# A change to a kernel

A Trainium2 kernel in Tile for eight cores. Each change is traced through the code before it is run; then its result is given, and at the end why.

## The inputs

From the reference program:

~~~python
D_MODEL = 2048
BATCH = 1
SEQ = 256
DEPTH = 1
GRID_W = 64
MEM_LEN = 256
EPS = 1e-6
NA_HEADS = 8
NA_HEAD_DIM = 128
NA_WIDTH = NA_HEADS * NA_HEAD_DIM
NA_ROWS_MAX = 8
NA_COLS = 16
MLA_HEADS = 8
MLA_Q_RANK = 512
MLA_KV_RANK = 256
MLA_NOPE_DIM = 128
MLA_ROPE_DIM = 64
MLA_V_DIM = 128
MLA_QK_DIM = MLA_NOPE_DIM + MLA_ROPE_DIM
MLA_WIDTH = MLA_HEADS * MLA_V_DIM
ROPE_THETA = 10000.0
Q_BLOCK = 128
D_MIX = NA_WIDTH + MLA_WIDTH
IN_WIDTH = 3 * NA_WIDTH + MLA_Q_RANK + MLA_KV_RANK + MLA_ROPE_DIM
X_HEADS = 4
X_HEAD_DIM = D_MODEL // X_HEADS
D_FF = ((8 * D_MODEL + 3 * 256 - 1) // (3 * 256)) * 256
kernel_name = "hybrid_natten_mla_encoder"
_drawn_inputs = setup_float32
def setup_float32(seed: int = 0) -> dict:
    key = jax.random.key(0)
    ks = jax.random.split(key, 24)
    def dense(k, shape, fan_in):
        return jax.random.normal(k, shape, jnp.float32) * (fan_in ** -0.5)
    def gain(k, shape):
        return 1.0 + 0.02 * jax.random.normal(k, shape, jnp.float32)
    L = DEPTH
    return {
        "x": jax.random.normal(ks[0], (BATCH, SEQ, D_MODEL), jnp.float32),
        "mem": jax.random.normal(ks[1], (BATCH, MEM_LEN, D_MODEL), jnp.float32),
        "ln_mix": gain(ks[2], (L, D_MODEL)),
        "w_in": dense(ks[3], (L, D_MODEL, IN_WIDTH), D_MODEL),
        "q_norm": gain(ks[4], (L, MLA_Q_RANK)),
        "kv_norm": gain(ks[5], (L, MLA_KV_RANK)),
        "w_uq": dense(ks[6], (L, MLA_Q_RANK, MLA_HEADS * MLA_QK_DIM), MLA_Q_RANK),
        "w_ukv": dense(ks[7], (L, MLA_KV_RANK, MLA_HEADS * (MLA_NOPE_DIM + MLA_V_DIM)), MLA_KV_RANK),
        "na_rpb": 0.1 * jax.random.normal(ks[8], (L, NA_HEADS, 2 * NA_ROWS_MAX - 1, 2 * NA_COLS - 1), jnp.float32),
        "na_out_norm": gain(ks[9], (L, NA_WIDTH)),
        "mla_out_norm": gain(ks[10], (L, MLA_WIDTH)),
        "w_out": dense(ks[11], (L, D_MIX, D_MODEL), D_MIX),
        "ln_mem": gain(ks[12], (L, D_MODEL)),
        "mem_norm": gain(ks[13], (L, D_MODEL)),
        "w_xq": dense(ks[14], (L, D_MODEL, D_MODEL), D_MODEL),
        "w_xk": dense(ks[15], (L, D_MODEL, D_MODEL), D_MODEL),
        "w_xv": dense(ks[16], (L, D_MODEL, D_MODEL), D_MODEL),
        "w_xo": dense(ks[17], (L, D_MODEL, D_MODEL), D_MODEL),
        "ln_ffn": gain(ks[18], (L, D_MODEL)),
        "w_gate": dense(ks[19], (L, D_MODEL, D_FF), D_MODEL),
        "w_up": dense(ks[20], (L, D_MODEL, D_FF), D_MODEL),
        "w_down": dense(ks[21], (L, D_FF, D_MODEL), D_FF),
        "final_norm": gain(ks[22], (D_MODEL,)),
    }
def setup_float32(seed=0):
    import zlib
    import numpy as np
    out = dict(_drawn_inputs(seed))
    spreads = {}
    factors = {'q_norm': 5.442,
     'kv_norm': 3.457,
     'na_out_norm': 5.333,
     'mla_out_norm': 5.487,
     'ln_mem': 8.0,
     'mem_norm': 8.0,
     'ln_ffn': 5.115,
     'final_norm': 2.828}
    for name, (base, spread) in spreads.items():
        noise = np.random.default_rng([zlib.crc32(name.encode()), seed]).standard_normal(out[name].shape)
        drawn = base * np.exp(spread * noise) if base else spread * noise
        out[name] = __import__('jax').numpy.asarray(drawn.astype(out[name].dtype))
    for name, factor in factors.items():
        out[name] = (out[name] * factor).astype(out[name].dtype)
    return out
def setup_inputs():
    return {k: jnp.asarray(v).astype(jnp.bfloat16) for k, v in setup_float32(0).items()}
~~~

## The kernel

This version passes the check below. Parts that the changes do not touch are left out, as marked.

~~~python
import numpy as np
from concourse import mybir, bass
F16 = mybir.dt.float16
F32 = mybir.dt.float32
BF = mybir.dt.bfloat16
AF = mybir.ActivationFunctionType
OP = mybir.AluOpType
AX = mybir.AxisListType
ALL = ("core_a", "core_b", "hbm")
EPS = 1e-6
def input_shard_spec():
    col = (None, None, ALL)
    return {
        "w_uq": col, "w_ukv": col, "w_out": col,
        "w_xq": col, "w_xk": col, "w_xv": col, "w_xo": col,
        "w_gate": col, "w_up": col, "w_down": (None, ALL, None),
        "na_rpb": (None, ALL, None, None),
        "na_out_norm": (None, ALL), "mla_out_norm": (None, ALL),
        "ln_mem": (None, ALL), "ln_ffn": (None, ALL),
    }
def _tables():
    i = np.arange(128)
# ... lines 23 to 25 left out
    rope = np.concatenate([np.tile(cos, (4, 1)), np.tile(np.concatenate([sin, -sin], 0), (2, 1))], 1)
# ... lines 27 to 31 left out
    R, p = i // 16, i % 16
# ... lines 33 to 36 left out
    J = np.zeros((128, 128), np.float16)
# ... lines 38 to 51 left out
def _pack(d):
    off, o = {}, 0
    for k, v in d.items():
        off[k] = (o, v.shape[1])
        o += v.shape[1]
    return np.concatenate(list(d.values()), 1), off
def kernel(tc, ins, outs):
    nc = tc.nc
    V, A, T, S, Q = nc.vector, nc.scalar, nc.tensor, nc.sync, nc.gpsimd
    rope_np, s8_np, d16 = _tables()
    b16, o16 = _pack(d16)
    t_rope = nc.inline_tensor(rope_np, name="tabrope")
# ... lines 64 to 66 left out
    G = [list(range(8))]
    W = {k: v[0] for k, v in ins.items() if k != "final_norm"}
    out = outs[0][0]
    SYNC = mybir.DependencyInfo(mybir.DependencyClass.Sync, mybir.DependencyReason.DATA)
    DEPTH = 4
    ET = mybir.EngineType
    ENG = {ET.PE, ET.Activation, ET.DVE, ET.Pool, ET.SP}
    with tc.sbuf_pool(name="perm", bufs=1) as PP, tc.psum_pool(name="ps", bufs=8) as PSP:
        def psum():
            return PSP.tile([128, 512], F32, name="psb", tag="psb")
        cur = [PP]
        def sb(shape, dt, name, tag=None):
            return cur[0].tile(shape, dt, name=name, tag=tag or name)
        c_all = sb([128, 8, 2, 256], F16, "c_all")
# ... lines 81 to 92 left out
        v_all = sb([128, 8, 2, 256], F16, "v_all")
        shared = [c_all, ssc, *y_all[0], *y_all[1], *ssy[0], *ssy[1], *u1_all, *ss1, *s_all, *ss2, *x2r, v_all]
        NS = 40
        with tc.collective(replica_groups=G, shared_outs=[t[:] for t in shared], sems=NS) as cc, tc.manual_schedule(engines=ENG):
            sems = list(cc.sems)
            def xch(dst, src, kind, pat):
                sem = sems.pop(0)
                inc = cc.remote_dma_broadcast_einops(dst, src, remote_sem=sem, **{kind: pat})
                cc.wait_inc(sem, inc, acquire=[dst])
            stream = []
            def wload(dst, src):
                d = S.dma_start(out=dst, in_=src)
                if len(stream) >= DEPTH:
                    tc.add_manual_dep(d.ins, stream[-DEPTH].ins.name, SYNC, reason="bounded DMA queue")
                stream.append(d)
            def rows(ap):
                return ap.rearrange("(k p) c -> p k c", p=128)
            def wload_k(tile, src, step):
                v = rows(src)
                n = v.shape[1]
                for k in range(0, n, step):
                    wload(tile[:, k:k + step, :], v[:, k:k + step, :])
# ... lines 115 to 119 left out
            def D(n):
                o, w = o16[n]
                return k16[:, o:o + w]
            w_out = sb([128, 16, 256], BF, "w_out")
            w_xq = sb([128, 16, 256], BF, "w_xq")
# ... lines 125 to 131 left out
            kxT = sb([128, 2, 256], F16, "kxT")
            def rsqrt(dst, src, scale=1.0):
                n = dst.shape[0]
                A.activation(dst, src, AF.Ln, bias=epst[0:n, :], scale=scale)
                A.activation(dst, dst, AF.Exp, scale=-0.5)
            def rstd_bcast(parts, sel, name):
                ps = psum()
                n = 0
                for ssd in parts:
                    w = ssd.shape[1]
                    T.matmul(ps[:, n:n + w], k8[:, sel, :], ssd, start=True, stop=True)
                    n += w
                r = sb([128, n], F32, name)
                rsqrt(r[:], ps[:, 0:n])
                return r
            def softmax_a(ps, name, scale=None):
                nm = sb([128, 1], F32, name + "nm")
                p = sb([128, 256], F16, name + "p")
                rs = sb([128, 1], F32, name + "rs")
                V.reduce_max(nm[:], ps[:, 0:256], axis=AX.X, negate=True)
                if scale is None:
                    A.activation(p[:], ps[:, 0:256], AF.Exp, bias=nm[:], accum_out=rs[:])
                else:
                    V.tensor_tensor(nm[:], nm[:], scale, op=OP.mult)
                    A.activation(p[:], ps[:, 0:256], AF.Exp, bias=nm[:], scale=scale, accum_out=rs[:])
                V.reciprocal(rs[:], rs[:])
                dg = sb([128, 128], F16, name + "dg")
                V.tensor_scalar(dg[:], id16[:], rs[:], None, op0=OP.mult)
                return p, dg, name
            def softmax_b(h):
                p, dg, name = h
                pt = psum()
                pT = sb([128, 2, 128], F16, name + "pT")
                for kt in range(2):
                    T.matmul(pt[:, kt * 128:(kt + 1) * 128], p[:, kt * 128:(kt + 1) * 128], dg[:], start=True, stop=True)
                V.tensor_copy(pT[:].rearrange("p a b -> p (a b)"), pt[:, 0:256])
                return pT
            def ssq_a(src, name):
                t = sb(list(src.shape), BF, "sq" + name)
                A.activation(t[:], src, AF.Square)
                return t
            def ssq_b(t, name, dst):
                shp = list(t.shape)
                ps = psum()
                w = shp[-1]
                if len(shp) == 3:
                    for c in range(shp[1]):
                        T.matmul(ps[0:1, 0:w], onesb[:], t[:, c, :], start=(c == 0), stop=(c == shp[1] - 1))
                else:
                    T.matmul(ps[0:1, 0:w], onesb[:], t[:], start=True, stop=True)
                r = sb([1, w], F32, "ssr" + name)
                cp = V.tensor_copy(r[:], ps[0:1, 0:w])
                xch(dst[:], r[:], "repeat", "R p t -> S (R p) t")
                return cp
            with tc.sbuf_pool(name="early", bufs=1) as EP, tc.sbuf_pool(name="early2", bufs=1) as EQ:
                cur[0] = EP
                w_c = EP.tile([128, 16, 128], BF, name="w_c")
                w_qkv = EP.tile([128, 3, 16, 128], BF, name="w_qkv")
                w_uq = EP.tile([128, 4, 192], BF, name="w_uq")
                w_ukv = EP.tile([128, 2, 256], BF, name="w_ukv")
                rope_t = EP.tile([128, 2, 256], F32, name="rope_t")
                brev = EP.tile([128, 2, 256], BF, name="brev")
                x_sb = EP.tile([128, 2, 2048], BF, name="x_sb", tag="xin")
                jk = u1_all[0][:].rearrange("p a b c -> p (a b c)").bitcast(BF)[:, 0:1024]
                grow = EP.tile([16, 128], BF, name="grow")
                grow2 = EP.tile([32, 128], BF, name="grow2")
                jk2 = u1_all[1][:].rearrange("p a b c -> p (a b c)").bitcast(BF)[:, 0:1024]
                w_xv = EQ.tile([128, 16, 256], BF, name="w_xv")
                warm = w_xv[:].rearrange("p a b -> p (a b)")
                ones32 = EP.tile([128, 128], F32, name="ones32")
                A.dma_start(out=id16[:], in_=t_id[:, :])
                for q in range(2):
                    for h in range(2):
                        wload(x_sb[:, q, h * 1024:(h + 1) * 1024], W["x"][q * 128:(q + 1) * 128, h * 1024:(h + 1) * 1024])
                        if q + h == 0:
                            S.dma_start(out=grow[:], in_=W["ln_mix"].rearrange("(k p) -> k p", p=128))
# ... lines 208 to 213 left out
                def warm_pe(n):
                    ps = psum()
                    for _ in range(n):
                        T.matmul(ps[:], warm[:, 0:128], warm[:, 0:512], start=True, stop=True)
                warm_pe(6)
                r0 = 0
# ... lines 220 to 225 left out
                    r0 += v.shape[0]
                spid = S.partition_id()
                coff = 3072 + (spid - spid // 7) * 128 - (spid // 6) * 64
                coff = nc.s_assert_within(coff, 3072, 3776, skip_runtime_bounds_check_because="pid is in range(8)")
                wload_k(w_c, W["w_in"][:, bass.ds(coff, 128)], 4)
                S.dma_start(out=k8[:].rearrange("p a b -> p (a b)"), in_=t_s8[:, :])
                wload_k(w_qkv[:, 0], W["w_in"][:, bass.ds(spid * 128, 128)], 4)
                wload(w_uq[:], rows(W["w_uq"]))
                wload(w_ukv[:], rows(W["w_ukv"]))
                def gains(src, n, dst):
                    ps = psum()
                    T.matmul(ps[:, 0:n], src[:], id16[0:n, 0:n], start=True, stop=True)
                    V.tensor_copy(dst, ps[:, 0:n])
                def transp(src, q, goff, dst, acts, mid=None):
                    for kg in range(4):
                        ps = psum()
                        for k in range(4):
                            T.matmul(ps[:, k * 128:(k + 1) * 128], src[:, q, (kg * 4 + k) * 128:(kg * 4 + k + 1) * 128], id16[:], start=True, stop=True)
                        nv = 4 - acts[kg]
                        if nv:
                            V.tensor_tensor(dst[:, kg * 4:kg * 4 + nv, q * 128:(q + 1) * 128], ps[:, 0:nv * 128].rearrange("p (a b) -> p a b", a=nv),
                                            g32[:, goff + kg * 4:goff + kg * 4 + nv].unsqueeze(2).broadcast_to([128, nv, 128]), op=OP.mult)
                        if mid is not None:
                            mid(kg)
                        for k in range(nv, 4):
                            kk = kg * 4 + k
                            A.activation(dst[:, kk, q * 128:(q + 1) * 128], ps[:, k * 128:(k + 1) * 128], AF.Copy, scale=g32[:, goff + kk:goff + kk + 1])
                class Stats:
                    def __init__(self, src, name):
                        self.src, self.name = src, name
                        self.s4 = sb([128, 2, 2], F32, "s4" + name)
                        self.s2 = sb([128, 2], F32, "s2" + name)
                    def half(self, q, h, dve=False):
                        v = self.src[:, q, h * 1024:(h + 1) * 1024]
                        if dve:
                            V.scalar_tensor_tensor(jk2, v, 1.0, v, op0=OP.mult, op1=OP.mult, accum_out=self.s4[:, q, h:h + 1])
                        else:
                            A.activation(jk, v, AF.Square, accum_out=self.s4[:, q, h:h + 1])
                    def sums(self):
                        V.tensor_tensor(self.s2[:], self.s4[:, :, 0], self.s4[:, :, 1], op=OP.add)
                        self.ds = EP.tile([128, 2, 128], F32, name="ds" + self.name, tag="ds")
                        for q in range(2):
                            V.tensor_scalar(self.ds[:, q, :], id32[:], self.s2[:, q:q + 1], None, op0=OP.mult)
                    def finish(self):
                        ps = psum()
                        T.matmul(ps[:, 0:256], ones32[:], self.ds[:].rearrange("p a b -> p (a b)"), start=True, stop=True)
                        self.row = EP.tile([128, 256], F32, name="Rr" + self.name)
                        rsqrt(self.row[:], ps[:, 0:256], 1.0 / 2048)
                        rsqrt(self.s2[:], self.s2[:], 1.0 / 2048)
                gains(grow, 16, g32[:, 0:16])
                xT = EQ.tile([128, 16, 256], F16, name="xT", tag="xT")
                stx = Stats(x_sb, "x")
                for q in range(2):
                    transp(x_sb, q, 0, xT, (0, 0, 0, 0) if q == 0 else (0, 0, 0, 4), lambda kg, q=q: stx.half(q, kg // 2) if kg % 2 == 0 else None)
                    if q == 0:
                        V.tensor_copy(id32[:], id16[:])
                gains(grow2, 32, g32[:, 16:48])
                stx.sums()
                gc = sb([128, 1], F32, "gc")
                vpid = V.partition_id()
# ... lines 286 to 289 left out
                for k in range(16):
                    T.matmul(psc[:, 0:256], w_c[:, k, :], xT[:, k, :], start=(k == 0), stop=(k == 15))
                    if k == 11:
                        stx.finish()
                c32 = sb([128, 256], F32, "c32")
                V.tensor_tensor(c32[:], psc[:, 0:256], stx.row[:], op=OP.mult)
                c_snd = sb([128, 2, 256], F16, "c_snd")
                A.activation(c_snd[:, 0, :], c32[:], AF.Copy, scale=gc[:])
                V.scalar_tensor_tensor(c_snd[:, 1, :], c32[:], gc[:], c_snd[:, 0, :], op0=OP.mult, op1=OP.subtract)
                sqc = ssq_a(c32[:], "c")
                xch(c_all[:], c_snd[:], "repeat", "R p h t -> S p R h t")
                mem_sb = EP.tile([128, 2, 2048], BF, name="mem_sb", tag="xin")
                for q in range(2):
                    for h in range(2):
                        wload(mem_sb[:, q, h * 1024:(h + 1) * 1024], W["mem"][q * 128:(q + 1) * 128, h * 1024:(h + 1) * 1024])
                qT = sb([128, 256], F16, "qT")
                kT = sb([128, 256], F16, "kT")
                vn = sb([128, 2, 128], F16, "vn")
                ps = psum()
                for k in range(8):
                    T.matmul(ps[:, 0:256], w_qkv[:, 0, k, :], xT[:, k, :], start=(k == 0), stop=False)
                ssr = ssq_b(sqc, "c", ssc)
                for k in range(8, 16):
                    T.matmul(ps[:, 0:256], w_qkv[:, 0, k, :], xT[:, k, :], start=False, stop=(k == 15))
                V.scalar_tensor_tensor(qT[:], ps[:, 0:256], 128 ** -0.5, stx.row[:], op0=OP.mult, op1=OP.mult)
                wload(rope_t[:].rearrange("p a b -> p (a b)"), t_rope[:, :])
                tc.add_manual_dep(stream[-1].ins, ssr.ins.name, SYNC, reason="send first")
                for j in (1, 2):
                    wload_k(w_qkv[:, j], W["w_in"][:, bass.ds(spid * 128 + j * 1024, 128)], 4)
                    if j == 1:
                        S.dma_start(out=k16[:], in_=t16[:, :])
                        for r in range(4):
                            S.dma_start(
                                out=brev[(r % 2) * 64:(r % 2) * 64 + 64, r // 2, :].rearrange("p (a b) -> p a b", a=4),
                                in_=bass.AP(ins["na_rpb"], 31 * (7 - r) - 48, [[1, 64], [31, 4], [1, 64]]))
                xo = EP.tile([128, 2, 256], BF, name="xo")
                wload(xo[:], rows(W["x"][:, bass.ds(spid * 256, 256)]))
                wload_k(w_out, W["w_out"], 4)
                w_xk = EQ.tile([128, 16, 256], BF, name="w_xk")
                wload_k(w_xk, W["w_xk"], 4)
                wload_k(w_xv, W["w_xv"], 4)
                wload_k(w_xq, W["w_xq"], 4)
                wload_k(w_xo, W["w_xo"], 4)
                for h, n in ((0, "w_gate"), (1, "w_up")):
                    wload_k(wga[:, h], W[n][:, 0:256], 4)
                memT = EQ.tile([128, 16, 256], F16, name="memT")
                stm = Stats(mem_sb, "m")
                for q in range(2):
                    transp(mem_sb, q, 16, memT, (0, 0, 2, 4))
                for q in range(2):
                    stm.half(q, 0)
                    stm.half(q, 1, True)
                stm.sums()
                def attn_out(q, m, pT, vt, g):
                    ps = psum()
                    for kt in range(2):
                        T.matmul(ps[:, 0:128], vt[:, kt, :], pT[:, kt, :], start=(kt == 0), stop=(kt == 1))
                    y = sb([128, 128], F16, f"y{q}{m}")
                    V.tensor_scalar(y[:], ps[:, 0:128], g, None, op0=OP.mult)
                    xch(y_all[q][m][:], y[:], "repeat", "R p t -> S p R t")
                    return ssq_a(ps[:, 0:128], f"y{q}{m}")
                cos, sin = rope_t[:, 0, :], rope_t[:, 1, :]
                def rope(E, src, name):
                    t = sb([128, 256], F32, name + "t")
                    u = sb([128, 256], F32, name + "u")
                    E.tensor_tensor(t[64:128, :], src[64:128, 0:256], cos[64:128, :], op=OP.mult)
                    E.tensor_tensor(u[64:96, :], src[96:128, 0:256], sin[96:128, :], op=OP.mult)
                    E.tensor_tensor(u[96:128, :], src[64:96, 0:256], sin[64:96, :], op=OP.mult)
                    E.tensor_tensor(t[64:128, :], t[64:128, :], u[64:128, :], op=OP.add)
                    return t
                kr32 = sb([128, 256], F32, "kr32")
                Q.tensor_tensor(kr32[64:128, :], c_all[64:128, 6, 0, :], c_all[64:128, 6, 1, :], op=OP.add)
                krot = rope(Q, kr32, "kr")
                kr = sb([128, 2, 256], F16, "kr")
                Q.tensor_copy(kr[64:128, 0, :], krot[64:128, :])
                Q.tensor_tensor(kr[64:128, 1, :], krot[64:128, :], kr[64:128, 0, :], op=OP.subtract)
                msk = sb([128, 2, 256], BF, "msk")
                for q in range(2):
                    Q.tensor_tensor(msk[:, q, :], brev[:, q, :], D("mask"), op=OP.add)
                def proj_T(w, k0, nk, c0, cn, p0=0):
                    ps = psum()
                    n = 0
                    for k in range(nk):
                        for h in range(2):
                            T.matmul(ps[p0:p0 + cn, 0:256], w[:, k, c0:c0 + cn], c_all[:, k0 + k, h, :], start=(n == 0), stop=(n == 2 * nk - 1))
                            n += 1
                    return ps
                psr = proj_T(w_uq, 0, 4, 128, 64, 64)
                Rkv = rstd_bcast([ssc[:]], 1, "Rkv")
                ps = psum()
                for kt in range(2):
                    T.matmul(ps[:, 2 * kt:2 * kt + 2], ssc[:, kt * 128:(kt + 1) * 128], k8[:, 0:2, 0], start=True, stop=True)
                RC = sb([128, 2, 2], F32, "RC")
                rsqrt(RC[:].rearrange("p a b -> p (a b)"), ps[:, 0:4])
                psk = proj_T(w_ukv, 4, 2, 0, 128)
                psq = proj_T(w_uq, 0, 4, 0, 128)
                stm.finish()
                qrot = rope(V, psr, "qr")
                kn = sb([128, 2, 256], F16, "kn")
                kn32 = sb([128, 256], F32, "kn32", tag="c32")
                qr = sb([128, 2, 256], F16, "qr")
                qn = sb([128, 2, 256], F16, "qn")
                V.tensor_tensor(kn32[:], psk[:, 0:256], Rkv[:], op=OP.mult)
                V.tensor_scalar(RC[:, :, 0], RC[:, :, 0], 192 ** -0.5, None, op0=OP.mult)
                A.activation(qr[64:128, 0, :], qrot[64:128, :], AF.Copy)
                A.activation(kn[:, 0, :], kn32[:], AF.Copy)
                A.activation(qn[:, 0, :], psq[:, 0:256], AF.Copy)
                V.tensor_tensor(qr[64:128, 1, :], qrot[64:128, :], qr[64:128, 0, :], op=OP.subtract)
                V.tensor_tensor(kn[:, 1, :], kn32[:], kn[:, 0, :], op=OP.subtract)
                V.tensor_tensor(qn[:, 1, :], psq[:, 0:256], qn[:, 0, :], op=OP.subtract)
                ps = psum()
                vm = sb([128, 2, 128], F16, "vm")
                for kt in range(2):
                    n = 0
                    for k in range(2):
                        for h in range(2):
                            T.matmul(ps[:, kt * 128:(kt + 1) * 128], c_all[:, 4 + k, h, kt * 128:(kt + 1) * 128], w_ukv[:, k, 128:256], start=(n == 0), stop=(n == 3))
                            n += 1
                    A.activation(vm[:, kt, :], ps[:, kt * 128:(kt + 1) * 128], AF.Copy, scale=RC[:, kt, 1:2])
                psm = []
                for q in range(2):
                    ps = psum()
                    qs = slice(q * 128, (q + 1) * 128)
                    hi = slice(64, 128)
                    mm = [(qn[:, 0, qs], kn[:, 0, :]), (qn[:, 0, qs], kn[:, 1, :]), (qn[:, 1, qs], kn[:, 0, :]),
                          (qr[hi, 0, qs], kr[hi, 0, :]), (qr[hi, 1, qs], kr[hi, 0, :]), (qr[hi, 0, qs], kr[hi, 1, :])]
                    for n, (l, r) in enumerate(mm):
                        T.matmul(ps[:, 0:256], l, r, start=(n == 0), stop=(n == len(mm) - 1))
                    psm.append(ps)
                hml = [softmax_a(psm[q], f"ml{q}", RC[:, q, 0:1]) for q in range(2)]
                ps = psum()
                for k in range(16):
                    T.matmul(ps[:, 0:256], w_qkv[:, 1, k, :], xT[:, k, :], start=(k == 0), stop=(k == 15))
                V.tensor_tensor(kT[:], ps[:, 0:256], stx.row[:], op=OP.mult)
                pTm = [softmax_b(hml[q]) for q in range(2)]
                sqml = [attn_out(q, 1, pTm[q], vm, gmla) for q in range(2)]
                psn = []
                for q in range(2):
                    ps = psum()
                    T.matmul(ps[:, 0:256], qT[:, q * 128:(q + 1) * 128], kT[:], start=True, stop=False)
                    T.matmul(ps[:, 0:256], D("J"), msk[:, q, :], start=False, stop=True)
                    psn.append(ps)
                hna = [softmax_a(psn[q], f"na{q}") for q in range(2)]
# ... lines 433 to 435 left out
                for q in range(2):
                    for k in range(16):
                        T.matmul(ps[:, q * 128:(q + 1) * 128], xT[:, k, q * 128:(q + 1) * 128], w_qkv[:, 2, k, :], start=(k == 0), stop=(k == 15))
                    A.activation(vn[:, q, :], ps[:, q * 128:(q + 1) * 128], AF.Copy, scale=stx.s2[:, q:q + 1])
                pT = [softmax_b(hna[q]) for q in range(2)]
                sqna = [attn_out(q, 0, pT[q], vn, gna) for q in range(2)]
                V.tensor_copy(sel32[:, 0, :], D("selh"))
                V.tensor_copy(sel32[:, 1, :], D("selsum"))
                for q in range(2):
                    ssq_b(sqna[q], f"y{q}0", ssy[q][0])
                pst = psum()
                for ct in range(2):
                    for q in range(2):
                        T.matmul(pst[:, ct * 256 + q * 128:ct * 256 + (q + 1) * 128], xo[:, q, ct * 128:(ct + 1) * 128], id16[:], start=True, stop=True)
                V.tensor_copy(xTo[:].rearrange("p a b -> p (a b)"), pst[:])
                cur[0] = PP
                def bc(r):
                    return r.unsqueeze(1).broadcast_to([128, 2, 128])
                def v2(ap):
                    return ap.rearrange("p (a b) -> p a b", a=2)
                x1 = [sb([128, 2, 128], F32, f"x1{q}") for q in range(2)]
                x2 = [sb([128, 2, 128], F32, f"x2{q}") for q in range(2)]
                def send_norm(xt, goff, dst, q, nm):
                    u = sb([128, 2, 128], F16, f"u{nm}{q}")
                    V.tensor_tensor(u[:], xt[:], g32[:, goff:goff + 2].unsqueeze(2).broadcast_to([128, 2, 128]), op=OP.mult)
                    xch(dst[:], u[:], "repeat", "R p c t -> S p R c t")
                    return ssq_a(xt[:], f"{nm}{q}")
                def out_mm(q, m):
                    ps = psum()
                    for ct in range(2):
                        for r in range(8):
                            T.matmul(ps[:, ct * 128:(ct + 1) * 128], w_out[:, m * 8 + r, ct * 128:(ct + 1) * 128],
                                     y_all[q][m][:, r, :], start=(r == 0), stop=(r == 7))
                    return ps
                def xk(dt):
                    ps = psum()
                    for k in range(16):
                        T.matmul(ps[:, 0:256], w_xk[:, k, dt * 128:(dt + 1) * 128], memT[:, k, :], start=(k == 0), stop=(k == 15))
                    V.scalar_tensor_tensor(kxT[:, dt, :], ps[:, 0:256], 512 ** -0.5, stm.row[:], op0=OP.mult, op1=OP.mult)
                vx = sb([128, 2, 256], F16, "vx")
                def xv(kt):
                    ps = psum()
                    for k in range(16):
                        T.matmul(ps[:, 0:256], memT[:, k, kt * 128:(kt + 1) * 128], w_xv[:, k, :], start=(k == 0), stop=(k == 15))
                    A.activation(vx[:, kt, :], ps[:, 0:256], AF.Copy, scale=stm.s2[:, kt:kt + 1])
                t1 = []
                for q in range(2):
                    ps = out_mm(q, 1)
                    Ry = rstd_bcast([ssy[q][1][:]], 2, f"Rm{q}")
                    t = sb([128, 2, 128], F32, f"t1{q}")
                    V.tensor_tensor(t[:], v2(ps[:, 0:256]), bc(Ry[:]), op=OP.mult)
                    V.tensor_tensor(t[:], t[:], xTo[:, :, q * 128:(q + 1) * 128], op=OP.add)
                    t1.append(t)
                sqa = []
                for q in range(2):
                    ps = out_mm(q, 0)
                    Ry = rstd_bcast([ssy[q][0][:]], 2, f"Rn{q}")
                    t2 = sb([128, 2, 128], F32, f"t2{q}", tag="t2")
                    V.tensor_tensor(t2[:], v2(ps[:, 0:256]), bc(Ry[:]), op=OP.mult)
                    V.tensor_tensor(x1[q][:], t1[q][:], t2[:], op=OP.add)
                    sqa.append(send_norm(x1[q], 42, u1_all[q], q, "a"))
                    if q == 1:
                        xk(0)
                    ssq_b(sqa[q], f"a{q}", ss1[q])
                xk(1)
                for q in range(2):
                    xv(q)
                xch(v_all[:], vx[:], "repeat", "R p k c -> S p R k c")
                def xq(q):
                    ps = psum()
                    for dt in range(2):
                        for k in range(16):
                            T.matmul(ps[:, dt * 128:(dt + 1) * 128], w_xq[:, k, dt * 128:(dt + 1) * 128], u1_all[q][:, k // 2, k % 2, :], start=(k == 0), stop=(k == 15))
                    R1 = rstd_bcast([ss1[q][:]], 3, f"R1{q}")
                    qx = sb([128, 2, 128], F16, f"qx{q}")
                    V.tensor_tensor(qx[:], v2(ps[:, 0:256]), bc(R1[:]), op=OP.mult)
                    return qx
                def scores(q, qx):
                    ps = psum()
                    for dt in range(2):
                        T.matmul(ps[:, 0:256], qx[:, dt, :], kxT[:, dt, :], start=(dt == 0), stop=(dt == 1))
                    sx = sb([128, 256], F32, f"sx{q}")
                    A.activation(sx[:], ps[:, 0:256], AF.Copy)
                    xch(s_all[q][:], sx[:], "rearrange", "R (S p) k -> S (R p) k")
                for q in range(2):
                    qx = xq(q)
                    scores(q, qx)
            with tc.sbuf_pool(name="late", bufs=1, reuse_waits="tile") as LP:
                wgb = LP.tile([128, 2, 16, 448], BF, name="wgb")
                w_d = LP.tile([128, 5, 2048], BF, name="w_d")
                w_d5 = LP.tile([128, 2, 512], BF, name="w_d5")
                for k in range(0, 16, 2):
                    for h, n in ((0, "w_gate"), (1, "w_up")):
                        wload(wgb[:, h, k:k + 2, :], rows(W[n][:, 256:704])[:, k:k + 2, :])
                wload(gfin[:], bass.AP(ins["final_norm"], 0, [[256, 8], [0, 16], [1, 256]]))
                for f in range(5):
                    for h in range(2):
                        wload(w_d[:, f, h * 1024:(h + 1) * 1024], W["w_down"][f * 128:(f + 1) * 128, h * 1024:(h + 1) * 1024])
                wd5 = W["w_down"][640:704, :].rearrange("p (a b c) -> p b a c", a=2, b=2)
                for h in range(2):
                    wload(w_d5[64 * h:64 * h + 64, :, :], wd5[:, h])
                hx = []
                for q in range(2):
                    ps = psum()
                    T.matmul(ps[:, 0:256], sel32[:, 0, :], s_all[q][:], start=True, stop=True)
                    hx.append(softmax_a(ps, f"xa{q}"))
                for q in range(2):
                    pT = softmax_b(hx[q])
                    ps = psum()
                    for d in range(16):
                        for kt in range(2):
                            T.matmul(ps[:, d * 16:(d + 1) * 16], v_all[:, d // 2, kt, (d % 2) * 128:(d % 2) * 128 + 128],
                                     pT[:, kt, (d // 4) * 32:(d // 4) * 32 + 16], start=(kt == 0), stop=(kt == 1))
                    o_s = sb([128, 16, 16], F16, f"o_s{q}")
                    V.tensor_copy(o_s[:].rearrange("p a b -> p (a b)"), ps[:, 0:256])
                    xch(o_all[q], o_s[:], "repeat", "R p d t -> S p R d t")
                sqb = []
                for q in range(2):
                    ps = psum()
                    for ct in range(2):
                        for d in range(16):
                            T.matmul(ps[:, ct * 128:(ct + 1) * 128], w_xo[:, d, ct * 128:(ct + 1) * 128], o_all[q][:, :, d, :], start=(d == 0), stop=(d == 15))
                    V.tensor_tensor(x2[q][:], v2(ps[:, 0:256]), x1[q][:], op=OP.add)
                    sq = send_norm(x2[q], 44, u2_all[q], q, "b")
                    ssq_b(sq, f"b{q}", ss2[q])
# ... lines 561 to 563 left out
                def gate_up(q):
                    R2 = []
                    def act(gp, up, np, nt, dsts):
# ... lines 567 to 570 left out
                        rb = R2[0][0:np, :].unsqueeze(1).broadcast_to([np, nt, 128])
                        rbu = rb if up[1] == 0 else R2[0][up[1]:up[1] + np, :].unsqueeze(1).broadcast_to([np, nt, 128])
                        V.tensor_tensor(g_, gp, rb, op=OP.mult)
                        A.activation(e_, g_, AF.Exp, scale=-1.0)
                        V.tensor_tensor(u_, up[0], rbu, op=OP.mult)
                        Q.tensor_tensor(u_, g_, u_, op=OP.mult)
                        A.activation(e_, e_, AF.Copy, bias=1.0)
                        V.reciprocal(e_, e_)
                        for d in dsts:
                            V.tensor_tensor(d, u_, e_, op=OP.mult)
                    def mm(ps, col, w, m0, mw, p0=0):
                        for k in range(16):
                            T.matmul(ps[p0:p0 + mw, col * 128:(col + 1) * 128], w[:, k, m0:m0 + mw], u2_all[q][:, k // 2, k % 2, :], start=(k == 0), stop=(k == 15))
                    def v3(ap):
                        return ap.rearrange("p (a b) -> p a b", b=128)
                    for gi in range(2):
                        ps = psum()
                        w, o = (wga, 0) if gi == 0 else (wgb, 0)
                        for h in range(2):
                            for m in range(2):
# ... lines 591 to 602 left out
                    act(v3(ps[0:64, 0:128]), (v3(ps[64:128, 0:128]), 64), 64, 1, [aT[q][0:64, 5:6, :], aT[q][64:128, 5:6, :]])
                def down(q, half, mid=None):
                    pp = [psum(), psum()]
                    last = q == 1 and half == 1
                    h0 = half * 1024
                    for i in range(2):
                        n = half * 2 + i
                        for f in range(5):
                            T.matmul(pp[i][:], aT[q][:, f, :], w_d[:, f, n * 512:(n + 1) * 512], start=(f == 0), stop=False)
                        if last:
                            T.matmul(pp[i][:], aT[q][64 * i:64 * i + 64, 5, :], w_d5[64 * i:64 * i + 64, half, :], start=False, stop=True)
                            if i == 0:
                                A.activation(part[q][:, h0:h0 + 512], pp[0][:], AF.Copy)
# ... lines 616 to 639 left out
                def final_b(q, h):
                    x3, ss3 = h
                    ps = psum()
                    T.matmul(ps[:, 0:1], sel32[:, 1, :], ss3[:], start=True, stop=True)
                    rsqrt(ss3[:], ps[:, 0:1])
                    fo = sb([128, 256], BF, f"fo{q}")
                    V.scalar_tensor_tensor(fo[:], x3[:], ss3[:], gfin[:], op0=OP.mult, op1=OP.mult)
                    xch(f_all[q], fo[:], "repeat", "R p n -> S p R n")
                    ov = out[q * 128:(q + 1) * 128, :].rearrange("(r p) (j n) -> j p r n", r=8, j=8)
                    for j in range(8):
                        (A if q == 1 and j % 2 else S).dma_start(out=ov[j], in_=f_all[q][16 * j:16 * j + 16, :, :])
# ... lines 651 to 667 left out
~~~

## The check

Each version is built for the chip and then run in the instruction-level simulator with its race detector on. The run must end, and the outputs must be finite and agree with the reference within bounds. A version can fail by a data race, a semaphore race, a deadlock, NaN or inf, wrong values, a read of memory that it has not written, or a refusal by the build. The simulator fills memory that was never written with NaN and refuses most reads of bytes that still belong to an earlier tile. Tile gives a tile its slot at its first write; tiles of one tag take their slots in the order in which the code first writes them, while other ready work may be reordered; a deadlock over slots is found when the kernel is built.

## Change 1, to the kernel above

~~~diff
--- before.py
+++ after.py
@@ -232,6 +232,7 @@
                 wload_k(w_qkv[:, 0], W["w_in"][:, bass.ds(spid * 128, 128)], 4)
                 wload(w_uq[:], rows(W["w_uq"]))
                 wload(w_ukv[:], rows(W["w_ukv"]))
+                wload(rope_t[:].rearrange("p a b -> p (a b)"), t_rope[:, :])
                 def gains(src, n, dst):
                     ps = psum()
                     T.matmul(ps[:, 0:n], src[:], id16[0:n, 0:n], start=True, stop=True)
@@ -250,17 +251,19 @@
                         for k in range(nv, 4):
                             kk = kg * 4 + k
                             A.activation(dst[:, kk, q * 128:(q + 1) * 128], ps[:, k * 128:(k + 1) * 128], AF.Copy, scale=g32[:, goff + kk:goff + kk + 1])
+                o_flat = c_all[:].rearrange("p a b c -> p (a b c)").bitcast(BF)
                 class Stats:
                     def __init__(self, src, name):
                         self.src, self.name = src, name
                         self.s4 = sb([128, 2, 2], F32, "s4" + name)
                         self.s2 = sb([128, 2], F32, "s2" + name)
                     def half(self, q, h, dve=False):
+                        a, b = (jk, jk2) if self.name == "x" else (o_flat[:, 0:1024], o_flat[:, 2048:3072])
                         v = self.src[:, q, h * 1024:(h + 1) * 1024]
                         if dve:
-                            V.scalar_tensor_tensor(jk2, v, 1.0, v, op0=OP.mult, op1=OP.mult, accum_out=self.s4[:, q, h:h + 1])
+                            V.scalar_tensor_tensor(b, v, 1.0, v, op0=OP.mult, op1=OP.mult, accum_out=self.s4[:, q, h:h + 1])
                         else:
-                            A.activation(jk, v, AF.Square, accum_out=self.s4[:, q, h:h + 1])
+                            A.activation(a, v, AF.Square, accum_out=self.s4[:, q, h:h + 1])
                     def sums(self):
                         V.tensor_tensor(self.s2[:], self.s4[:, :, 0], self.s4[:, :, 1], op=OP.add)
                         self.ds = EP.tile([128, 2, 128], F32, name="ds" + self.name, tag="ds")
@@ -299,9 +302,8 @@
                 sqc = ssq_a(c32[:], "c")
                 xch(c_all[:], c_snd[:], "repeat", "R p h t -> S p R h t")
                 mem_sb = EP.tile([128, 2, 2048], BF, name="mem_sb", tag="xin")
-                for q in range(2):
-                    for h in range(2):
-                        wload(mem_sb[:, q, h * 1024:(h + 1) * 1024], W["mem"][q * 128:(q + 1) * 128, h * 1024:(h + 1) * 1024])
+                for h in range(2):
+                    wload(mem_sb[:, 0, h * 1024:(h + 1) * 1024], W["mem"][0:128, h * 1024:(h + 1) * 1024])
                 qT = sb([128, 256], F16, "qT")
                 kT = sb([128, 256], F16, "kT")
                 vn = sb([128, 2, 128], F16, "vn")
@@ -312,8 +314,10 @@
                 for k in range(8, 16):
                     T.matmul(ps[:, 0:256], w_qkv[:, 0, k, :], xT[:, k, :], start=False, stop=(k == 15))
                 V.scalar_tensor_tensor(qT[:], ps[:, 0:256], 128 ** -0.5, stx.row[:], op0=OP.mult, op1=OP.mult)
-                wload(rope_t[:].rearrange("p a b -> p (a b)"), t_rope[:, :])
-                tc.add_manual_dep(stream[-1].ins, ssr.ins.name, SYNC, reason="send first")
+                for h in range(2):
+                    wload(mem_sb[:, 1, h * 1024:(h + 1) * 1024], W["mem"][128:256, h * 1024:(h + 1) * 1024])
+                    if h == 0:
+                        tc.add_manual_dep(stream[-1].ins, ssr.ins.name, SYNC, reason="send first")
                 for j in (1, 2):
                     wload_k(w_qkv[:, j], W["w_in"][:, bass.ds(spid * 128 + j * 1024, 128)], 4)
                     if j == 1:
@@ -323,23 +327,18 @@
                                 out=brev[(r % 2) * 64:(r % 2) * 64 + 64, r // 2, :].rearrange("p (a b) -> p a b", a=4),
                                 in_=bass.AP(ins["na_rpb"], 31 * (7 - r) - 48, [[1, 64], [31, 4], [1, 64]]))
                 xo = EP.tile([128, 2, 256], BF, name="xo")
+                wload_k(w_out, W["w_out"], 4)
                 wload(xo[:], rows(W["x"][:, bass.ds(spid * 256, 256)]))
-                wload_k(w_out, W["w_out"], 4)
                 w_xk = EQ.tile([128, 16, 256], BF, name="w_xk")
                 wload_k(w_xk, W["w_xk"], 4)
+                wload_k(w_xq, W["w_xq"], 4)
                 wload_k(w_xv, W["w_xv"], 4)
-                wload_k(w_xq, W["w_xq"], 4)
                 wload_k(w_xo, W["w_xo"], 4)
                 for h, n in ((0, "w_gate"), (1, "w_up")):
                     wload_k(wga[:, h], W[n][:, 0:256], 4)
                 memT = EQ.tile([128, 16, 256], F16, name="memT")
                 stm = Stats(mem_sb, "m")
-                for q in range(2):
-                    transp(mem_sb, q, 16, memT, (0, 0, 2, 4))
-                for q in range(2):
-                    stm.half(q, 0)
-                    stm.half(q, 1, True)
-                stm.sums()
+                transp(mem_sb, 0, 16, memT, (0, 0, 2, 4))
                 def attn_out(q, m, pT, vt, g):
                     ps = psum()
                     for kt in range(2):
@@ -363,9 +362,6 @@
                 kr = sb([128, 2, 256], F16, "kr")
                 Q.tensor_copy(kr[64:128, 0, :], krot[64:128, :])
                 Q.tensor_tensor(kr[64:128, 1, :], krot[64:128, :], kr[64:128, 0, :], op=OP.subtract)
-                msk = sb([128, 2, 256], BF, "msk")
-                for q in range(2):
-                    Q.tensor_tensor(msk[:, q, :], brev[:, q, :], D("mask"), op=OP.add)
                 def proj_T(w, k0, nk, c0, cn, p0=0):
                     ps = psum()
                     n = 0
@@ -376,27 +372,26 @@
                     return ps
                 psr = proj_T(w_uq, 0, 4, 128, 64, 64)
                 Rkv = rstd_bcast([ssc[:]], 1, "Rkv")
+                psq = proj_T(w_uq, 0, 4, 0, 128)
+                psk = proj_T(w_ukv, 4, 2, 0, 128)
                 ps = psum()
                 for kt in range(2):
                     T.matmul(ps[:, 2 * kt:2 * kt + 2], ssc[:, kt * 128:(kt + 1) * 128], k8[:, 0:2, 0], start=True, stop=True)
                 RC = sb([128, 2, 2], F32, "RC")
-                rsqrt(RC[:].rearrange("p a b -> p (a b)"), ps[:, 0:4])
-                psk = proj_T(w_ukv, 4, 2, 0, 128)
-                psq = proj_T(w_uq, 0, 4, 0, 128)
-                stm.finish()
-                qrot = rope(V, psr, "qr")
                 kn = sb([128, 2, 256], F16, "kn")
                 kn32 = sb([128, 256], F32, "kn32", tag="c32")
                 qr = sb([128, 2, 256], F16, "qr")
                 qn = sb([128, 2, 256], F16, "qn")
+                qrot = rope(V, psr, "qr")
+                A.activation(qr[64:128, 0, :], qrot[64:128, :], AF.Copy)
+                A.activation(qn[:, 0, :], psq[:, 0:256], AF.Copy)
                 V.tensor_tensor(kn32[:], psk[:, 0:256], Rkv[:], op=OP.mult)
+                V.tensor_tensor(qr[64:128, 1, :], qrot[64:128, :], qr[64:128, 0, :], op=OP.subtract)
+                A.activation(kn[:, 0, :], kn32[:], AF.Copy)
+                V.tensor_tensor(qn[:, 1, :], psq[:, 0:256], qn[:, 0, :], op=OP.subtract)
+                V.tensor_tensor(kn[:, 1, :], kn32[:], kn[:, 0, :], op=OP.subtract)
+                rsqrt(RC[:].rearrange("p a b -> p (a b)"), ps[:, 0:4])
                 V.tensor_scalar(RC[:, :, 0], RC[:, :, 0], 192 ** -0.5, None, op0=OP.mult)
-                A.activation(qr[64:128, 0, :], qrot[64:128, :], AF.Copy)
-                A.activation(kn[:, 0, :], kn32[:], AF.Copy)
-                A.activation(qn[:, 0, :], psq[:, 0:256], AF.Copy)
-                V.tensor_tensor(qr[64:128, 1, :], qrot[64:128, :], qr[64:128, 0, :], op=OP.subtract)
-                V.tensor_tensor(kn[:, 1, :], kn32[:], kn[:, 0, :], op=OP.subtract)
-                V.tensor_tensor(qn[:, 1, :], psq[:, 0:256], qn[:, 0, :], op=OP.subtract)
                 ps = psum()
                 vm = sb([128, 2, 128], F16, "vm")
                 for kt in range(2):
@@ -406,6 +401,9 @@
                             T.matmul(ps[:, kt * 128:(kt + 1) * 128], c_all[:, 4 + k, h, kt * 128:(kt + 1) * 128], w_ukv[:, k, 128:256], start=(n == 0), stop=(n == 3))
                             n += 1
                     A.activation(vm[:, kt, :], ps[:, kt * 128:(kt + 1) * 128], AF.Copy, scale=RC[:, kt, 1:2])
+                msk = sb([128, 2, 256], BF, "msk")
+                for q in range(2):
+                    Q.tensor_tensor(msk[:, q, :], brev[:, q, :], D("mask"), op=OP.add)
                 psm = []
                 for q in range(2):
                     ps = psum()
@@ -443,6 +441,7 @@
                 V.tensor_copy(sel32[:, 1, :], D("selsum"))
                 for q in range(2):
                     ssq_b(sqna[q], f"y{q}0", ssy[q][0])
+                transp(mem_sb, 1, 16, memT, (0, 0, 2, 4))
                 pst = psum()
                 for ct in range(2):
                     for q in range(2):
@@ -486,6 +485,10 @@
                     V.tensor_tensor(t[:], v2(ps[:, 0:256]), bc(Ry[:]), op=OP.mult)
                     V.tensor_tensor(t[:], t[:], xTo[:, :, q * 128:(q + 1) * 128], op=OP.add)
                     t1.append(t)
+                for q in range(2):
+                    stm.half(q, 0)
+                    stm.half(q, 1, True)
+                stm.sums()
                 sqa = []
                 for q in range(2):
                     ps = out_mm(q, 0)
@@ -495,12 +498,10 @@
                     V.tensor_tensor(x1[q][:], t1[q][:], t2[:], op=OP.add)
                     sqa.append(send_norm(x1[q], 42, u1_all[q], q, "a"))
                     if q == 1:
+                        stm.finish()
                         xk(0)
                     ssq_b(sqa[q], f"a{q}", ss1[q])
                 xk(1)
-                for q in range(2):
-                    xv(q)
-                xch(v_all[:], vx[:], "repeat", "R p k c -> S p R k c")
                 def xq(q):
                     ps = psum()
                     for dt in range(2):
@@ -519,7 +520,9 @@
                     xch(s_all[q][:], sx[:], "rearrange", "R (S p) k -> S (R p) k")
                 for q in range(2):
                     qx = xq(q)
+                    xv(q)
                     scores(q, qx)
+                xch(v_all[:], vx[:], "repeat", "R p k c -> S p R k c")
             with tc.sbuf_pool(name="late", bufs=1, reuse_waits="tile") as LP:
                 wgb = LP.tile([128, 2, 16, 448], BF, name="wgb")
                 w_d = LP.tile([128, 5, 2048], BF, name="w_d")
~~~

### Trace

**Step 1. Hunks, in order.**
- The `rope_t` load now follows `w_ukv`, early on the S queue.
- `o_flat`, a flat BF view of `c_all`, is new. `half` writes junk to `o_flat[:, 0:1024]` (A) or `[2048:3072]` (V) for "m", and still to `jk`/`jk2` for "x".
- `mem_sb` half 0 loads before the `ssc` send. Half 1 loads after it and carries the "send first" edge.
- `w_out` and `xo` swap, as do `w_xq` and `w_xv`.
- Only `transp(mem_sb, 0, ...)` stays early. `transp(mem_sb, 1, ...)` moves before `pst`, the four `stm.half` calls and `stm.sums` after the `t1` loop, and `stm.finish` before `xk(0)`.
- `msk` moves behind `vm`.
- `psq`, `psk`, the RC work and the qr/qn/kn splits are reordered.
- `xv(q)` moves between `xq(q)` and `scores`, and the `v_all` exchange moves behind both scores.

**Step 2. `rope_t`.** Its writer is the moved `wload`; its readers are `cos` and `sin` in `rope`, much later. It is an EP tile with its own tag, so no slot is shared. The load adds one entry to `stream`, and each entry waits for the one four earlier, so all edges point backwards. Closed by `rope_t = EP.tile(... name="rope_t")`, which stands above the new load.

**Step 3. Shape and legality of `o_flat`.** `c_all` is `[128, 8, 2, 256]` F16, or 4096 elements per partition. The bitcast to BF keeps 2 bytes, so 4096 elements remain. Slices 0:1024 and 2048:3072 fit, both match `v` at `[128, 1024]`, and A and V may both write SBUF. For "x" the tuple still selects `jk` and `jk2`; `o_flat` is only named there, not accessed.

**Step 4. Junk against the arrival and readers of `c_all`.** Does the junk overwrite something still needed? Element 0 starts R=0, 1024 starts R=2, 2048 starts R=4 and 3072 starts R=6. So A's junk covers R 0 and 1, and V's covers R 4 and 5. The readers are `kr32` (R 6), `proj_T` for psr and psq (R 0 to 3), psk (4, 5) and vm (4, 5), all written earlier in the code. Tile orders a later write of a tile behind its tracked readers, and PE's reads stand behind `cc.wait_inc(sem, inc, acquire=[dst])` on the whole `c_all`. After vm no printed line reads it as c data. No loss.

**Step 5. Junk against later remote writes.** `o_all` and `u2_all` are absent from `shared` and their definitions are left out, yet both receive through `xch`. They must therefore lie within listed buffers, and `c_all` is a candidate: two `o_all` of 8·16·16 = 2048 elements make exactly 4096. Can a fast core X write o into a slow core Y's `c_all` while Y is still writing junk?

X's o needs `pT`, from `softmax_a` on `s_all[q]`, which is acquired only when every core has sent. Y's `sx` comes from `kxT`, whose writer multiplies by `stm.row[:]`. That row comes from `finish`, whose matmul reads `self.ds`, made from `s2`, which `sums` adds from all four `s4` cells. Each `s4` cell is the `accum_out` of the very instruction that writes junk. So Y's four junk writes precede Y's first score send, at q=0 as at q=1, since `scores(0)` needs both `kxT` halves and each uses `stm.row`.

Remote writes that can arrive before the scores go to `c_all` itself (over), `ssc`, `y_all`, `ssy`, `u1_all`, `ss1`, `s_all` and `v_all`. The last seven are separate entries of `shared`, and `u2`, `ss2`, `x2r` and `f` sends come after o. Whatever the aliases are, the chain through `s_all` covers them.

**Step 6. Would `jk` have been in danger for "x"?** `stx.half` writes into `u1_all`; it precedes that core's c send through `stx.sums` and `stx.row`. Others send u1 only after receiving y, and the MLA y is made only after every core's c has arrived. This is still ordered.

**Step 7. `mem_sb`.** It takes `x_sb`'s slot in tag "xin". `x_sb`'s last readers are the x transposes and `stx.half`, all earlier in the code. Half 0 is read by the early transp. Half 1 is loaded before `transp(mem_sb, 1, ...)`, as written and tracked. Does the edge from the half 1 load to `ssr` close a cycle? `ssr` is a V copy of a PE result from `sqc`; it needs `w_c`, `k8` and `xT`, and `w_qkv[:, 0]` precedes it on PE, all loaded earlier on S. No cycle.

**Step 8. `memT` and the late statistics.** The writers of `memT[:, :, 128:256]` are the second transp; its first full reader is `xk(0)`, later. `dsm` shares tag "ds" with `dsx`; the latter's only reader is the matmul in `stx.finish`, long before. `Rrm` and `dsm` are EP tiles first written while EP is still open. `stm.s2` is rewritten by `finish` before `xv` scales by it. `stm.row` is written before both `xk`.

**Step 9. Engine order in the reordered MLA block.** A: Rkv rsqrt, qr0, qn0, kn0, RC rsqrt, vm. V: qrot, kn32, qr1, qn1, kn1, RC scale. kn32 waits on Rkv; qr1 on qr0; kn0 on kn32; qn1 on qn0; kn1 on kn0; RC scale on RC rsqrt. Each edge meets an instruction whose own predecessors are already done, so the order is acyclic. `softmax_a` reads RC after its scale. `kn32` reuses the "c32" slot, whose last reads were before the c send.

**Step 10. PSUM.** psr, Rkv, psq, psk and the RC tile make five open, and vm a sixth, out of eight; the removed `stm.finish` bank leaves more room. In `psq`, A's read for qn0 precedes V's read, which takes qn0 as input, so they do not meet in one bank. The Trainium skill says two engines in one bank and quadrant collide even on reads. In the transp tile with `acts` 2 the V and A reads are of one tile, which Tile's same-bank tracking serializes. Later, transp's four tiles drain through V and A behind already issued work.

**Step 11. Moved `msk` and `xv`.** Pool computes only kr before `msk`; psn reads it afterwards. `D("mask")` and `brev` are loaded early on S. PE's `xv(q)` reads `memT` and `w_xv`; the `w_xv` load now follows `w_xq` but needs no later event. A's vx precedes A's sx for the same q.

**Step 12. Semaphores.** `sems.pop(0)` now hands `s_all` its semaphores before `v_all`, identically on all cores, and the count is unchanged. Each core issues both score sends before the v send, so a wait on s never depends on an unsent v. `v_all` is first read by the o matmuls, behind the moved exchange. The late pool's loads still follow every send.

**Step 13. Forecast.** No fault followed from any step. The riskiest access is the junk into `c_all`, possibly under `o_all`; it is closed by `V.scalar_tensor_tensor(kxT[:, dt, :], ..., stm.row[:], ...)`, which ties every score send to the finished junk. The remaining doubt is in the unseen alias lines. The version should pass.

Verdict before the run: it passes the check (chance of passing: 89 in 100).

### Result

The version passed the check.

## Why change 1 passed

A near version failed with a data race:

~~~text
concourse.bass_interp.WorkerRaceCondition: Worker process crashed during simulation: 2 (exit code 1), 3 (exit code 1), 4 (exit code 1), 5 (exit code 1), 7 (exit code 1), 8 (exit code 1)
Worker 2 raised bass_rust.RaceCondition: Multi-core race on u1_all0_110: prior op issued by core 1, current op issued by core 0 (detected on core 1)
WRITE(u1_all0_110) without proper synchronization with prior op WRITE(u1_all0_110) which is core 1 Activation instruction #52, but this WRITE is only synchronized with core 1 Activation instructions through #39.
[cut]
~~~

From that version to this one:

~~~diff
--- before.py
+++ after.py
@@ -252,4 +252,5 @@
                             kk = kg * 4 + k
                             A.activation(dst[:, kk, q * 128:(q + 1) * 128], ps[:, k * 128:(k + 1) * 128], AF.Copy, scale=g32[:, goff + kk:goff + kk + 1])
+                o_flat = c_all[:].rearrange("p a b c -> p (a b c)").bitcast(BF)
                 class Stats:
                     def __init__(self, src, name):
@@ -258,9 +259,10 @@
                         self.s2 = sb([128, 2], F32, "s2" + name)
                     def half(self, q, h, dve=False):
+                        a, b = (jk, jk2) if self.name == "x" else (o_flat[:, 0:1024], o_flat[:, 2048:3072])
                         v = self.src[:, q, h * 1024:(h + 1) * 1024]
                         if dve:
-                            V.scalar_tensor_tensor(jk2, v, 1.0, v, op0=OP.mult, op1=OP.mult, accum_out=self.s4[:, q, h:h + 1])
+                            V.scalar_tensor_tensor(b, v, 1.0, v, op0=OP.mult, op1=OP.mult, accum_out=self.s4[:, q, h:h + 1])
                         else:
-                            A.activation(jk, v, AF.Square, accum_out=self.s4[:, q, h:h + 1])
+                            A.activation(a, v, AF.Square, accum_out=self.s4[:, q, h:h + 1])
                     def sums(self):
                         V.tensor_tensor(self.s2[:], self.s4[:, :, 0], self.s4[:, :, 1], op=OP.add)
~~~

The change moves the memory statistics behind the `t1` loop, after this core's y and `ssy` sends. From this core a peer needs nothing later than those to form `x1` and push u1, so junk still written to `jk` (a view of `u1_all[0]`) can meet that push. The near version did this: "prior op WRITE(u1_all0_110) which is core 1 Activation instruction #52", with core 0's u1 push ordered only through #39. The only printed Activation writes to that buffer are `A.activation(jk, v, AF.Square, ...)`; those for "x" precede the c send, which every u1 push follows, so #52 is one of `stm.half`.

The rule, from settled facts: `rearrange=` and `repeat=` are pushes, and `cc.wait_inc` delays the receiver's own later accesses and not the push, so a local write of the receiver that does not follow that wait must be ordered before the push by something the sender waits for.

Here `a, b = ... (o_flat[:, 0:1024], o_flat[:, 2048:3072])` puts the junk into `c_all`. Its printed remote write and its c readers come earlier. Any later o or u2 push into it (the `o_all` and `u2_all` lines are left out) needs every core's scores: junk, `accum_out`, `s2`, `ds`, `stm.row`, `kxT`, `sx`, `s_all`.

In the starting kernel `jk` was safe because the statistics stood before the y sends: Activation is FIFO, and `softmax_a` followed the junk there. Both near hunks carry the fix. The chip was not run.

The trace in hindsight. The forecast was right. Step 5 decided it, with step 4 clearing the readers: each core's junk precedes its first score send. Recounted: 512 elements per R put the junk on R 0 and 1, and on R 4 and 5.

Step 12 is false in "The late pool's loads still follow every send": `xch(o_all[q], ...)`, `send_norm(x2[q], ...)` and `xch(f_all[q], ...)` stand after those loads. It does not touch the outcome.

Step 5's placing of `o_all` and `u2_all` rested on left-out lines, though its chain holds for either place. Step 7's "needs `w_c`, `k8` and `xT`" is not shown for `k8` by printed lines, and its "all loaded earlier on S" is loose: `xT` is computed from `x_sb`, and `id16` is loaded on A. No cycle follows from either. The pass settles the alias doubt for the simulator only. Step 6 treated `jk` for "x" and did not consider the moved "m" statistics there, the near version's fault.

To carry over. When a local scratch write into a buffer that peers push to moves later, check that the peers' push waits on something this core sends after that write; the receiver's `cc.wait_inc` does not hold the sender.
